# A change to a kernel

A Trainium2 kernel in raw Bass. Each change is traced through the code before it is run; then its result is given, and at the end why.

## The inputs

From the reference program:

~~~python
D_MODEL = 1024
BATCH = 1
SEQ = 256
DEPTH = 2
CHUNK = 64
Q_BLOCK = 128
A_HEADS = 8
A_HEAD_DIM = 64
A_WIDTH = A_HEADS * A_HEAD_DIM
IDX_HEADS = 8
IDX_DIM = 64
TOPK_MAX = 256
B_HEADS = 8
B_Q_LORA = 384
B_KV_LORA = 256
B_NOPE = 64
B_ROPE = 32
B_QK = B_NOPE + B_ROPE
B_V = 64
B_WIDTH = B_HEADS * B_V
ROPE_BASE = 10000.0
REL_BUCKETS = 32
REL_MAX_DIST = 128
D_FF = 2816
CONV_W = 3
EPS = 1e-6
IN_SIZES = (A_WIDTH, A_WIDTH, A_WIDTH,
            IDX_HEADS * IDX_DIM, IDX_DIM, IDX_HEADS,
            B_Q_LORA, B_KV_LORA, B_ROPE,
            D_MODEL, D_MODEL)
IN_COLS = 3 * A_WIDTH + IDX_HEADS * IDX_DIM + IDX_DIM + IDX_HEADS + B_Q_LORA + B_KV_LORA + B_ROPE + 2 * D_MODEL
DEPTH_2 = 1
CTX_LEN = 256
GRID_W = 64
H_A = 4
DK_A = 128
DV_A = 128
C_A = H_A * DV_A
SHORT_CONV = 5
H_B = 8
N_B = 64
C_B = H_B * N_B
LORA_W = 64
LORA_A = 64
LORA_G = 128
A_COLS = 4 * C_A + 4 * H_A
B_COLS = 3 * C_B + 2 * LORA_W + 2 * LORA_A + LORA_G
N_GROUPS = 4
EXPERTS_PER_GROUP = 8
def setup_inputs(seed=0):
    out = dict(first_inputs(seed))
    for name, value in second_inputs(seed + 1).items():
        if name != "x":
            out[name + "_2"] = value
    return out
def setup_inputs(seed=0):
    import zlib
    import numpy as np
    out = dict(_drawn_inputs(seed))
    spreads = {}
    factors = {'rel_bias': 2.832,
     'a_q_norm': 8.0,
     'a_k_norm': 6.389,
     'b_cq_norm': 8.0,
     'b_ckv_norm': 7.262,
     'b_q_norm': 8.0,
     'b_k_norm': 8.0,
     'b_gate': 8.0,
     'conv_b': 3.935,
     'c_ctx_2': 23.728,
     'ada_b_2': 6.837,
     'norm_mix_g_2': 5.797,
     'norm_ffn_g_2': 23.212,
     'gdn_a_log_2': 4.444,
     'gdn_onorm_g_2': 49.494,
     'rwkv_w2_2': 36.0,
     'rwkv_a0_2': 8.0,
     'rwkv_a2_2': 3.142,
     'rwkv_k_k_2': 53.176,
     'rwkv_k_a_2': 6.174,
     'rwkv_lnx_g_2': 64.0,
     'rwkv_lnx_b_2': 200.0,
     'router_grp_b_2': 200.0,
     'router_exp_b_2': 64.0,
     'ctx_2': 8.0,
     'rwkv_w0_2': 8.0}
    for name, (base, spread) in spreads.items():
        noise = np.random.default_rng([zlib.crc32(name.encode()), seed]).standard_normal(out[name].shape)
        drawn = base * np.exp(spread * noise) if base else spread * noise
        out[name] = __import__('jax').numpy.asarray(drawn.astype(out[name].dtype))
    for name, factor in factors.items():
        out[name] = (out[name] * factor).astype(out[name].dtype)
    return out
~~~

## The kernel

This version passes the check below. Parts that the changes do not touch are left out, as marked.

~~~python
import math
from contextlib import ExitStack
from itertools import chain, zip_longest
import concourse.bass as bass
import numpy as np
from concourse import mybir
ALU = mybir.AluOpType
ACT_F = mybir.ActivationFunctionType
AX = mybir.AxisListType.X
F32 = mybir.dt.float32
U8 = mybir.dt.uint8
P = 128
D = 1024
KD = D // P
S = 256
TT = S // P
DEPTH = 2
HEADS = 8
HD = 64
TOPK = 64
QK_B = 96
# ... lines 22 to 30 left out
Z_QA, Z_KA, Z_VA, Z_QI, Z_KI, Z_WI, Z_CQ, Z_CKV, Z_KR, Z_GA, Z_GB = (
# ... lines 32 to 36 left out
N_EXP = 32
CH = 64
# ... lines 39 to 56 left out
def offsets(parts):
    out, at = {}, 0
    for name, n in parts:
# ... lines 60 to 109 left out
        before = (s < t) if d == 0 else (s > t)
# ... lines 111 to 141 left out
class Count:
# ... lines 143 to 145 left out
        self.bank = 0
    def of(self, name):
        return {"pe": self.pe, "dve": self.dve, "act": self.act, "pool": self.pool}[name]
class Carve:
    def __init__(self, base, at=0):
        self.base, self.at = base, at
    def __call__(self, *dims):
        n = int(np.prod(dims))
        out = self.base[:, self.at:self.at + n]
        self.at += n
        assert self.at <= self.base.shape[1], (self.at, self.base.shape)
# ... lines 157 to 164 left out
def build(nc, stream, experts_in, experts_out, cols, rows, k1, k2, lora, x_in, ctx_in, rel_bias, out):
    sizes = slab_sizes()
    starts = np.concatenate([[0], np.cumsum(sizes)]).tolist()
    with ExitStack() as ctx:
        def sb(name, shape, dt=F32):
            return ctx.enter_context(nc.sbuf_tensor(name, shape, dt))
        def sem(name):
            return ctx.enter_context(nc.semaphore(name))
# ... lines 173 to 179 left out
        pair = [ctx.enter_context(nc.psum_tensor(f"pair{i}", [P, 2, 512], F32)) for i in range(4)]
        bank = [pair[i // 2][:, i % 2, :] for i in range(8)]
# ... lines 182 to 203 left out
        pe_done, dve_done, act_done, pool_done = sem("pe_done"), sem("dve_done"), sem("act_done"), sem("pool_done")
        dve_link, act_link, pool_link = sem("dve_link"), sem("act_link"), sem("pool_link")
# ... lines 206 to 208 left out
        def program(PE=None, DVE=None, ACT=None, POOL=None, SP=None):
            c = Count()
            links = {"dve": 0, "act": 0, "pool": 0}
            bank_free = [None] * 8
            done = {"pe": pe_done, "dve": dve_done, "act": act_done, "pool": pool_done}
            def link(ins):
                if DVE:
                    links["dve"] += 1
                    ins.then_inc(dve_link, 1)
                    DVE.wait_ge(dve_link, links["dve"])
                if ACT:
                    links["act"] += 1
                    ins.then_inc(act_link, 1)
                    ACT.wait_ge(act_link, links["act"])
                if POOL:
                    links["pool"] += 1
                    ins.then_inc(pool_link, 1)
                    POOL.wait_ge(pool_link, links["pool"])
            def settle(eng):
                for name in ("pe", "dve", "act", "pool"):
                    if c.of(name):
                        eng.wait_ge(done[name], c.of(name))
                if c.sp:
                    eng.wait_ge(loaded, 16 * c.sp)
            def take(b):
                if PE and bank_free[b]:
                    PE.wait_ge(done[bank_free[b][0]], bank_free[b][1])
                return bank[b]
# ... lines 237 to 248 left out
            slot_of = {g: n for n, g in enumerate(fetched[:NEXP_SLOT])}
# ... lines 250 to 253 left out
            for n, g in enumerate(fetched):
# ... lines 255 to 317 left out
            def read_out(b, fn_act=None, fn_dve=None):
                m = c.pe
                if fn_act:
# ... lines 321 to 324 left out
                    bank_free[b] = ("act", c.act)
                else:
# ... lines 327 to 330 left out
                    bank_free[b] = ("dve", c.dve)
# ... lines 332 to 336 left out
            def same_half(u):
                h = 4 * (u // 2) + u % 2
                return HD * (u % 2), (h, h + 2)
            tt = nc.vector.tensor_tensor
            mm = nc.tensor.matmul
            copy_act = lambda dst, src: nc.scalar.activation(dst, src, ACT_F.Copy)
            in_columns = lambda a: a.rearrange("p h n -> p (h n)")
            turn_blocks = lambda dst, src: nc.vector.transpose(in_columns(dst), in_columns(src))
            def pe_after(fn, *marks):
                if PE:
                    for who, n in marks:
                        PE.wait_ge(done[who], n)
                    fn().then_inc(pe_done, 1)
                c.pe += 1
                return "pe", c.pe
            def dve_after(fn, *marks):
                if DVE:
                    for who, n in marks:
                        DVE.wait_ge(done[who], n)
                    fn().then_inc(dve_done, 1)
                c.dve += 1
                return "dve", c.dve
# ... lines 359 to 372 left out
            def out_act(b, fn, *marks):
                bank_free[b] = act_after(fn, *marks)
                return bank_free[b]
            def out_dve(b, fn, *marks):
                bank_free[b] = dve_after(fn, *marks)
                return bank_free[b]
# ... lines 379 to 390 left out
            bias = get(TT, HEADS, S)
            gate_bias = get(2 * D)
            kbT = get(HEADS, S)
            qaT, kaT, kiT = get(4, S), get(4, S), get(1, S)
            qb_at = get.at
            qiT, sq = get(4, S), get(1024)
            qbT = Carve(arena, qb_at)(HEADS, S)
            cqT, ckvT = get(3, S), get(2, S)
            kv = get(TT, D)
            kb = get(TT, HEADS, QK_B)
            score, selm = get(TT, S), get(TT, S)
            yT = [get(4, S), get(4, S)]
            kidup = get(TT, 2, HD)
# ... lines 404 to 432 left out
            small = Carve(kc2, K2A["all"])
            states = [small(4, CH) for _ in range(2)]
            def k2a(name, n=P, at=0):
                return kc2[:, K2A[name] + at:K2A[name] + at + n]
            def row(name, n=512, at=0):
                return rw[:, ROW[name] + at:ROW[name] + at + n]
            hid = z.rearrange("p a b -> p (a b)")[:, 0:FT * S].rearrange("p (a b) -> p a b", a=FT)
            xn = work.rearrange("p (m d) -> p m d", m=TT)
            flat_rel = rel.rearrange("p a h s -> p (a h s)")
            pr = [flat_rel[:, 512 * i:512 * i + 512].rearrange("p (h s) -> p h s", h=2) for i in range(2)]
            pT = [flat_rel[:, 1024 + 512 * i:1536 + 512 * i] for i in range(2)]
            if SP:
                x_rows = x_in.rearrange("b (m p) d -> p (b m) d", p=P)
                SP.dma_start(x[:, 0, :], x_rows[:, 0, :]).then_inc(x_full[0], 16)
                SP.dma_start(ident, k1[:, 0:P]).then_inc(turn_full, 16)
                SP.dma_start(cc[:, :], cols).then_inc(turn_full, 16)
                SP.dma_start(x[:, 1, :], x_rows[:, 1, :]).then_inc(x_full[1], 16)
            load_slab(0)
            if SP:
                SP.dma_start(ss[0:32, 40:40 + HEADS], rel_bias).then_inc(loaded, 16)
                SP.dma_start(kc[:, P:K1["flip"]], k1[:, P:K1["flip"]]).then_inc(loaded, 16)
# ... lines 454 to 463 left out
            def modulation_products(j, b):
                g, part = divmod(j, 4)
                w = open_slab()
                if part == 0:
                    take(b)
                def products():
# ... lines 470 to 475 left out
                p = pe_after(products, *conds_mark)
                close_slab()
                if part == 3:
                    return act_after(lambda: copy_act(mrow, bank[b][:, :]), p)
            def modulation_columns(g, b, a_row):
# ... lines 481 to 485 left out
                out_dve(b, lambda: tt(mod[:, 16 * g:16 * g + 16, :].rearrange("p (q t) w -> p q t w", q=4),
# ... lines 487 to 489 left out
            def row_norm(m, *marks, src=None, dst=None, at=0):
                s1 = ss[:, at + m:at + m + 1]
                src, dst = (x, xn) if src is None else (src, dst)
                def squares():
                    link(nc.scalar.activation(dst[:, m, :], src[:, m, :], ACT_F.Square, accum_out=s1))
                    return copy_act(dst[:, m, 0:1], dst[:, m, 0:1])
# ... lines 496 to 502 left out
            def context_rows(mark):
# ... lines 504 to 524 left out
                for m in range(TT):
                    normed_ctx = row_norm(m, mark, src=ctx_sb, dst=ctx_n, at=4)
                    yield
                    for e in range(2):
                        take(7)
# ... lines 530 to 535 left out
                        def columns_out():
                            for i in range(4):
# ... lines 538 to 540 left out
                                last = (nc.scalar.activation(o, v, ACT_F.Identity, scale=g, bias=s) if e
                                        else nc.vector.tensor_scalar(o, v, g, s, ALU.mult, ALU.add))
                            return last
                        ctx_turned.append((out_act if e else out_dve)(7, columns_out, p, m_gain))
                        yield
            cleared, ctx_turned = [], []
            def turn_rows_to(dst, src, m, by_act_first, norm_col, *marks, which=None, banks=None, at=0, shift_at=0):
                banks = banks or ((0, 1) if m == 0 else (2, 3))
                out = []
                for b in banks:
                    take(b)
# ... lines 552 to 557 left out
                for e in range(2):
                    b = banks[e]
                    on_act = (e == 0) == by_act_first
                    def columns_out():
                        for i in range(4):
                            k = 4 * (i // 2) + 2 * e + i % 2
                            o, v = dst[:, k, at + m * P:at + (m + 1) * P], bank[b][:, P * i:P * i + P]
                            if which is not None:
                                g, s = gain[:, k, which:which + 1], mod[:, shift_at + k, which:which + 1]
                                last = (nc.scalar.activation(o, v, ACT_F.Identity, scale=g, bias=s) if on_act
                                        else nc.vector.tensor_scalar(o, v, g, s, ALU.mult, ALU.add))
                            elif norm_col is None:
                                last = copy_act(o, v) if on_act else nc.vector.tensor_copy(o, v)
# ... lines 571 to 575 left out
                    out.append((out_act if on_act else out_dve)(b, columns_out, p))
                return out
            def turn_jobs(jobs, banks, by_act_first, *marks):
                out = []
                for g in range(0, len(jobs), 2):
                    group, b = jobs[g:g + 2], banks[(g // 2) % len(banks)]
                    take(b)
                    def turn_all():
                        for j, (src, dst, n, scale) in enumerate(group):
# ... lines 585 to 590 left out
                    def columns_out():
                        for j, (src, dst, n, scale) in enumerate(group):
                            v = bank[b][0:n, j * TT * P:(j + 1) * TT * P]
                            if on_act:
                                last = (copy_act(dst, v) if scale is None
# ... lines 596 to 600 left out
                    out.append((out_act if on_act else out_dve)(b, columns_out, p))
# ... lines 602 to 629 left out
            def seen(m):
                return P * (m + 1)
# ... lines 632 to 642 left out
            def bias_rows():
# ... lines 644 to 646 left out
                take(5)
                p = pe_after(lambda: mm(bank[5][0:HEADS, 0:2 * S - 1], ss[0:32, 40:40 + HEADS],
                                        kc[0:32, K1["bucket"]:K1["bucket"] + 2 * S - 1], start=True, stop=True))
                m_rows = out_act(5, lambda: copy_act(rows_sb[0:HEADS, 0:2 * S - 1], bank[5][0:HEADS, 0:2 * S - 1]), p)
# ... lines 651 to 661 left out
            for l in range(DEPTH):
# ... lines 663 to 669 left out
                z_mark, gate_added = {}, None
                if l == 0:
                    turned = {0: first_turn(0, 0)}
                def z_half(s, m, w):
# ... lines 674 to 677 left out
                    take(b)
# ... lines 679 to 681 left out
                    for j, k in enumerate(K_ORDER):
# ... lines 683 to 691 left out
                    z_mark[s, m] = out_act(b, lambda: copy_act(z[:, m, 512 * s:512 * s + n], bank[b][:, 0:n]), ("pe", c.pe))
                    lo, hi = max(512 * s, Z_GA), 512 * s + n
                    if lo < hi:
                        gate_added = pool_after(lambda: nc.gpsimd.tensor_tensor(
                            z[:, m, lo:hi], z[:, m, lo:hi], gate_bias[:, lo - Z_GA:hi - Z_GA], ALU.add), z_mark[s, m])
# ... lines 697 to 704 left out
                blk = lambda base, n=P: (lambda m: z[:, m, base:base + n])
# ... lines 706 to 718 left out
                z45 = [z_mark[s, m] for s in (4, 5) for m in range(TT)]
                a_low = head_roots(lowrank, 2, head_sums(lowrank, 2, *z45))
                m_low = head_scales(lowrank, 2, a_low)
                def doubled():
                    for m in range(TT):
                        last = nc.gpsimd.tensor_copy(kidup[:, m, :, :], z[:, m, Z_KI:Z_KI + HD].unsqueeze(1)
                                                     .to_broadcast([P, 2, HD]))
                    return last
                g_dup = pool_after(doubled, *z45)
                def index_weights():
                    for m in range(TT):
                        last = nc.vector.tensor_scalar(wi[:, m, :], z[:, m, Z_WI:Z_WI + HEADS],
                                                       HEADS ** -0.5 * HD ** -0.5, None, ALU.mult)
# ... lines 732 to 734 left out
                if l == 0:
                    if PE:
                        PE.wait_ge(falling_full, 16 * (TT + 1))
                    bias_marks = []
                    for m in range(TT):
                        for h in range(0, HEADS, 2):
                            b = (h // 2) % 4
                            take(b)
                            turned_bias = bank[b][:, 0:2 * seen(m)].rearrange("p (h s) -> p h s", h=2)
                            p = pe_after(lambda: mm(turned_bias, flip, falling[:, m, h:h + 2, 0:seen(m)], start=True, stop=True))
                            o = bias[:, m, h:h + 2, 0:seen(m)]
                            if b % 2:
                                bias_marks.append(out_act(b, lambda: copy_act(o, turned_bias), p))
                            else:
                                bias_marks.append(out_dve(b, lambda: nc.vector.tensor_copy(o, turned_bias), p))
                modulation_products(4 * l, 5)
                z3 = [z_mark[3, m] for m in range(TT)]
                cols_up = turn_jobs([(blk(Z_QI + P * i), qiT[:, i, :], P, None) for i in range(4)]
                                    + [(lambda m: kidup[:, m, :, :].rearrange("p a b -> p (a b)"), kiT[:, 0, :], P, None)]
# ... lines 754 to 756 left out
                def up_products(left, kt, n, out_):
                    w = open_slab()
                    for m in range(TT):
                        for h0 in range(0, n, 512):
# ... lines 761 to 763 left out
                            take(b)
                            def products():
# ... lines 766 to 769 left out
                            p = pe_after(products, *cols_up)
                            upped.append(out_act(b, lambda: copy_act(out_[:, m, h0:h0 + nn], bank[b][:, 0:nn]), p))
                    close_slab()
                upped = []
                z_slab(0)
                index_used = {}
                for i in range(2 * 4):
                    m, u = divmod(i, 4)
                    base, heads = same_half(u)
# ... lines 779 to 791 stand in the diff
                    def add_heads():
                        for j, h in enumerate(heads):
                            if h == 0:
                                link(nc.vector.tensor_scalar(scores, r[:, j, :], wi[:, m, h:h + 1], None, ALU.mult))
                            elif j == 0:
                                link(nc.vector.scalar_tensor_tensor(scores, r[:, j, :], wi[:, m, h:h + 1], scores,
                                                                    ALU.mult, ALU.add))
                            else:
# ... lines 800 to 802 left out
                    index_used[i] = dve_after(add_heads, a, m_wi if i == 0 else index_used[i - 1])
                up_products(cqT, 3, 768, uqz)
                up_products(ckvT, 2, 1024, kv)
                def select():
                    shown = [score[:, m, 0:seen(m)] for m in range(TT)]
                    for m in range(TT):
                        hidden = kc[:, K1["hidden"] + m * S:K1["hidden"] + m * S + seen(m)]
# ... lines 810 to 817 left out
                    for m in range(TT):
                        last = nc.vector.tensor_scalar(selm[:, m, 0:seen(m)], shown[m], TAKEN / 2, HIDDEN,
                                                       ALU.is_gt, ALU.mult)
                    return last
                m_sel = dve_after(select, index_used[7])
                def rotate():
                    for m in range(TT):
                        qv = uqz[:, m, :].rearrange("p (h d) -> p h d", d=QK_B)
                        kr = z[:, m, Z_KR:Z_KR + ROPE].unsqueeze(1)
                        for v, base, h in ((qv, 64, HEADS), (kr, 0, 1)):
                            cs = kc[:, K1["cos"] + 16 * m:K1["cos"] + 16 * m + 16].unsqueeze(1).to_broadcast([P, h, 16])
                            sn = kc[:, K1["sin"] + 16 * m:K1["sin"] + 16 * m + 16].unsqueeze(1).to_broadcast([P, h, 16])
                            x1, x2 = v[:, :, base:base + 16], v[:, :, base + 16:base + 32]
# ... lines 831 to 837 left out
                        kvm = kv[:, m, :].rearrange("p (h d) -> p h d", d=P)
                        nc.vector.tensor_copy(kb[:, m, :, 0:HD], kvm[:, :, 0:HD])
                        last = nc.vector.tensor_copy(kb[:, m, :, HD:QK_B], kr.to_broadcast([P, HEADS, ROPE]))
                    return last
                m_rot = dve_after(rotate, *upped, *z45, m_low)
                latent = [(v, HEADS, QK_B) for m in range(TT)
                          for v in (uqz[:, m, :].rearrange("p (h d) -> p h d", d=QK_B), kb[:, m, :, :])]
# ... lines 845 to 849 left out
                plain = [(z[:, m, 0:1024].rearrange("p (h d) -> p h d", d=HD), 16, HD) for m in range(TT)]
                d_qk = head_sums(plain, 8, *[z_mark[s, m] for s in (0, 1) for m in range(TT)], m_lat)
                z_slab(2)
                a_qk = head_roots(plain, 8, d_qk)
                modulation_products(4 * l + 2, 5)
                m_qk = head_scales(plain, 8, a_qk)
                latent_up = turn_jobs([(lambda m, i=i: uqz[:, m, QK_B * i:QK_B * i + QK_B], qbT[0:QK_B, i, :], QK_B,
                                        col(f"bq{l}")[0:QK_B]) for i in range(HEADS)]
                                      + [(lambda m, i=i: kb[:, m, i, :], kbT[0:QK_B, i, :], QK_B, col(f"bk{l}")[0:QK_B])
                                         for i in range(HEADS)], (0, 1, 2, 3, 4), l == 0, m_lat, a_qk)
                plain_up = turn_jobs([(blk(Z_QA + P * i), qaT[:, i, :], P, col(f"aq{l}")) for i in range(4)]
                                     + [(blk(Z_KA + P * i), kaT[:, i, :], P, col(f"ak{l}")) for i in range(4)],
# ... lines 862 to 892 stand in the diff
                            mask = kc[:, K1["hidden"] + m * S:K1["hidden"] + m * S + n]
                            link(nc.vector.scalar_tensor_tensor(p, lg, QK_B ** -0.5,
                                                                mask.unsqueeze(1).to_broadcast([P, 2, n]),
# ... lines 896 to 902 stand in the diff
                                                        accum_out=mx[:, 2 + i % 2, j:j + 1])
                        return last
                    prob_m[i] = act_after(exps, m_shift)
                def normalise(i):
                    br, m, u = units[i]
                    n, parts = seen(m), m + 1
                    p = pr[i % 2][:, :, 0:n]
                    def divided():
                        link(nc.vector.reciprocal(mx[:, 2 + i % 2, :], mx[:, 2 + i % 2, :]))
                        return tt(p, p, mx[:, 2 + i % 2, :].unsqueeze(2).to_broadcast([P, 2, n]), ALU.mult)
                    m_div = dve_after(divided, prob_m[i])
                    b = 2 + i % 2
                    take(b)
                    def turn_probs():
                        for j in range(2):
                            for k in range(parts):
                                at = (parts * j + k) * P
                                last = nc.tensor.transpose(bank[b][:, at:at + P], p[:, j, k * P:(k + 1) * P], ident)
                        return last
                    turned_m[i] = pe_after(turn_probs, m_div)
                    copied_m[i] = out_act(b, lambda: copy_act(pT[i % 2][:, 0:2 * n], bank[b][:, 0:2 * n]), turned_m[i],
# ... lines 924 to 945 stand in the diff
                        for m in range(TT):
                            yield from z_half(s, m, w)
                            if m == TT - 1:
                                close_slab()
                            yield
                y_out = {}
                fill = gate_slabs()
                logits(0)
                modulation_columns(l, 4, a_row)
                for i in range(len(units) + 2):
                    if i + 1 < len(units):
                        logits(i + 1)
                    next(fill, None)
                    if i < len(units):
                        softmax(i)
                    if 1 <= i <= len(units):
                        normalise(i - 1)
                    if i >= 2:
                        weigh(i - 2)
                all_of(fill)
                gated = {}
                for m in range(TT):
                    for br, at in ((0, Z_GA), (1, Z_GB)):
                        g = z[:, m, at:at + D]
                        gated[br, m] = act_after(lambda: nc.scalar.activation(g, g, ACT_F.Sigmoid), gate_added)
                merged, merged_m = xn, {}
                def gated_products(br, m, w):
                    for h0 in (0, 512):
                        b = turn()
                        take(b)
                        def products():
                            for k in range(4):
                                last = mm(bank[b][:, :], yT[br][:, k, m * P:(m + 1) * P], w[:, k * D + h0:k * D + h0 + 512],
                                          start=(k == 0), stop=(k == 3))
                            return last
                        p = pe_after(products, y_out[br])
                        g = z[:, m, (Z_GA, Z_GB)[br] + h0:(Z_GA, Z_GB)[br] + h0 + 512]
                        o = merged[:, m, h0:h0 + 512]
                        def weighted():
                            if br == 0:
# ... lines 986 to 988 left out
                        merged_m[m] = out_dve(b, weighted, p, gated[br, m])
# ... lines 990 to 995 left out
                turn_merged = lambda m: turn_rows_to(hT, merged[:, m, :], m, l == 0, None, merged_m[m], z_mark[9, 1])
# ... lines 997 to 1000 left out
                def add_x(b, m, h, *marks):
                    o = x[:, m, 512 * h:512 * h + 512]
                    return out_dve(b, lambda: tt(o, o, bank[b][:, :], ALU.add), *marks)
                for m in range(TT):
                    for h in range(2):
                        b = 4 + 2 * m + h
                        take(b)
                        def products():
# ... lines 1009 to 1012 left out
                        p = pe_after(products, *turned[m])
# ... lines 1014 to 1023 left out
                def up_tile(i, w, b, t0, t1, *marks):
                    def products():
# ... lines 1026 to 1031 left out
                    return pe_after(products, *marks)
                up_bank = lambda i: (4 + i) % 7
                w = open_slab()
                for i in range(2):
                    take(up_bank(i))
# ... lines 1037 to 1039 left out
                for i in range(FT):
# ... lines 1041 to 1043 left out
                    else:
                        if i % 2 == 0:
                            w = open_slab()
                        take(b)
# ... lines 1048 to 1052 left out
                    def first_tap():
                        for j in range(2):
                            last = nc.scalar.activation(o[:, j, :], bank[b][:, j * S:(j + 1) * S], ACT_F.Identity,
                                                        scale=tap(2, j), bias=tap(3, j))
# ... lines 1057 to 1068 left out
                    d = out_dve(b, other_taps, a)
# ... lines 1070 to 1080 left out
                for b in down_bank:
                    take(b)
# ... lines 1083 to 1120 left out
            heads = lambda a: a.rearrange("p (h d) -> p h d", d=CH)
# ... lines 1122 to 1125 left out
            def project(T, s, w):
# ... lines 1127 to 1129 left out
                take(b)
                def products():
# ... lines 1132 to 1135 left out
                p = pe_after(products, *(ctx_turned if T < 2 else [m_uC]))
                o, v = bc[:, T, at:at + n], bank[b][:, 0:n]
                if b % 2:
                    part_mark[T, s] = out_act(b, lambda: copy_act(o, v), p)
                else:
                    part_mark[T, s] = out_dve(b, lambda: nc.vector.tensor_copy(o, v), p)
            def shift(s, seqs=(0, 1)):
                at = PARTS[s][0]
                for seq in seqs:
                    n = used_columns(s, seq)
                    both = []
                    for i in range(2):
                        b = turn(4)
                        both.append(b)
                        take(b)
                        def products():
# ... lines 1152 to 1154 left out
                        p = pe_after(products, part_mark[2 * seq, s], part_mark[2 * seq + 1, s])
                    for i in range(2):
# ... lines 1157 to 1161 left out
                        shifted[s] = out_dve(b, add_shift, p)
                    yield
            shifted = {}
# ... lines 1165 to 1222 left out
            a_low = act_after(squash, shifted[3])
# ... lines 1224 to 1229 left out
            m_keysums = dve_after(key_sums, shifted[1], *cleared)
# ... lines 1231 to 1235 left out
            for T in range(T2):
                b = 4 + T
                take(b)
# ... lines 1239 to 1245 left out
                def low_out():
                    last = copy_act(flat(loT[:, T, :, :]), bank[b][:, 0:2 * P])
                    return copy_act(gT[:, T - 2, :], bank[b][:, 2 * P:3 * P]) if T >= 2 else last
                low_turned.append(out_act(b, low_out, p))
# ... lines 1250 to 1268 left out
            half = [slice(0, CH), slice(CH, P)]
# ... lines 1270 to 1274 left out
            def chain_unit(n, d):
# ... lines 1276 to 1278 left out
                pr = pair[d]
                by_head = pr.rearrange("p g (i w n) -> p (g i) w n", i=4, w=2)
                by_chunk = pr.rearrange("p c (i w n) -> p c i w n", i=4, w=2)
                full = [pr[:, b, :].rearrange("p (h n) -> p h n", n=CH) for b in range(2)]
# ... lines 1283 to 1286 left out
                v, bb, kd, aa = [heads(a) for a in (bc[:, T, 1024:1536], bbs[par][d], kds[par][d], aas[par][d])]
                head_of = lambda q: 2 * (q % 4) + q // 4
                mask = lambda name: by8(k2a(f"{name}{d}", CH))
                ready, before = prepared[n, d], step_end.get((n - 1, d), (shifted[0], shifted[2]))
# ... lines 1291 to 1331 left out
                m_av = act_after(lambda: copy_act(av, full[1]), p_av)
                m_xt = m_av
                for level in range(1, LEVELS):
# ... lines 1335 to 1337 left out
                    if level < LEVELS - 1:
                        p = pe_after(lambda: in_chunk(full[0], Xt, Y), m_y, m_xt)
                        m_x = act_after(lambda: copy_act(X, full[0]), p)
                        m_xt = dve_after(lambda: turn_blocks(Xt, X), m_x)
                    else:
                        p = pe_after(lambda: in_chunk(full[1], Y, Xt), m_y, m_xt)
                        m_xt = act_after(lambda: copy_act(Xt, full[1]), p)
# ... lines 1345 to 1354 left out
                m_wt = act_after(lambda: copy_act(Wt, by_chunk[:, :, :, 0, :]), p_wt)
                yield
                moved = pr[:, 1, :].rearrange("p (w i n) -> p w i n", w=2, i=4)[:, 0, :, :]
# ... lines 1358 to 1363 left out
                def values():
# ... lines 1365 to 1369 left out
                p = pe_after(values, m_wt)
# ... lines 1371 to 1430 left out
            def prep_unit(n, d):
# ... lines 1432 to 1446 left out
                def unit_keys():
                    link(nc.gpsimd.tensor_tensor(kk, k, row("k_k"), ALU.mult))
                    return nc.gpsimd.tensor_tensor(heads(kk), heads(kk), rsk[:, T, :].unsqueeze(2).to_broadcast([P, RH, CH]),
# ... lines 1450 to 1518 left out
                a_at = act_after(lambda: copy_act(flat(aTs[par][d]), b1[:, :]), p)
                m_rt = ()
                if late:
                    m_rt = (act_after(lambda: copy_act(flat(rTs[par][d]), b0[:, :]), p),)
# ... lines 1523 to 1525 left out
                if late:
                    def bonus_sum():
                        if step == 0:
                            return nc.vector.tensor_reduce(bonus[:, T - 2, :], heads(rkk), AX, ALU.add)
                        link(nc.vector.tensor_reduce(bonus_add[:, d, :], heads(rkk), AX, ALU.add))
# ... lines 1531 to 1537 left out
                a_bt = act_after(lambda: copy_act(bTs[d], b0[:, :].rearrange("p (a b) -> p a b", a=4)), p, *used)
# ... lines 1539 to 1557 left out
            bt, gt, soft, rest, lg = [mid(T2, 8) for _ in range(5)]
# ... lines 1559 to 1597 left out
            def finish_tile(m):
# ... lines 1599 to 1605 left out
                def centre():
# ... lines 1607 to 1609 left out
                    link(tt(heads(room), ym, ym, ALU.mult))
                    link(nc.vector.tensor_reduce(var, heads(room), AX, ALU.add))
# ... lines 1612 to 1615 left out
                def finish_y():
# ... lines 1617 to 1620 left out
                    link(tt(heads(room), heads(bc[:, 2 + m, 1024:1536]), wide(bonus[:, m, :]), ALU.mult))
# ... lines 1622 to 1631 left out
                def columns_out():
                    for i in range(4):
                        o = ybT[:, i, :].rearrange("p (r w) -> p w r", w=64)[:, 32 * m:32 * m + 32, :]
                        last = copy_act(o, bk_[:, P * i:P * i + P].rearrange("p (w r) -> p w r", r=4))
# ... lines 1636 to 1644 left out
            def project(j, w):
                nonlocal zz_mark
                i, b = CONV_ORDER[j], CONV_BANKS[j % 3]
                def products():
                    for n, (k, part) in enumerate(K_BACK):
# ... lines 1650 to 1660 left out
                p = pe_after(products, *(prepared_all if j < 2 else rwkv_end if j == 2 else [out_of[CONV_ORDER[j - 3]]]))
                if i < 12:
                    f = first_token(i) // S
                    out_of[i] = act_after(lambda: copy_act(
# ... lines 1665 to 1670 left out
            def taps(i):
# ... lines 1672 to 1682 left out
                def smooth():
                    here = slice(first_token(i), T2 * P)
# ... lines 1685 to 1697 left out
            def convolve():
                for j, i in enumerate(CONV_ORDER):
# ... lines 1700 to 1719 left out
            def gates():
# ... lines 1721 to 1741 left out
                def log1p():
# ... lines 1743 to 1746 left out
                    link(nc.vector.tensor_scalar(lg, rest, 1.0 / 17, None, ALU.mult))
                    for n in (15, 13, 11, 9, 7, 5, 3):
                        link(nc.vector.scalar_tensor_tensor(lg, lg, 1.0 / n, rest, ALU.add, ALU.mult))
                    link(nc.vector.scalar_tensor_tensor(lg, lg, 1.0, soft, ALU.add, ALU.mult))
                    link(nc.vector.tensor_scalar(lg, lg, 2.0, None, ALU.mult))
                    link(nc.vector.scalar_tensor_tensor(gt, gt, 0.0, lg, ALU.max, ALU.add))
# ... lines 1753 to 1760 left out
                for d, o in enumerate((bk4, bk5)):
                    p = pe_after(lambda: turn_rows(o, gt, d), m_gt)
                    turned.append(act_after(lambda: copy_act(gcr[0:4, d, :], o[0:4, :]), p))
                def running(d):
                    n, nb = T2 * P, T2 * P // 16
                    reset, reset_b = k2n("reset16", n)[0:4, :], k2n("reset4", nb)[0:4, :]
                    way = slice(None, None, 1 if d == 0 else -1)
# ... lines 1768 to 1774 left out
                    here, prev = (slice(1, 4), slice(0, 3)) if d == 0 else (slice(0, 3), slice(1, 4))
# ... lines 1776 to 1828 left out
                for d, o in enumerate((bk4, bk5)):
                    p = pe_after(lambda: turn_rows(o, bk, d), m_order)
                    gates_end.append(act_after(lambda: copy_act(btr[0:4, d, :], o[0:4, :]), p))
# ... lines 1832 to 1867 left out
            def tokens(T, c_):
                return slice(P * T + CH * c_, P * T + CH * c_ + CH)
# ... lines 1870 to 1875 left out
            def turn_tiles():
# ... lines 1877 to 1879 left out
                for T in range(T2):
                    tk = slice(P * T, P * T + P)
# ... lines 1882 to 1889 left out
                    a_v = act_after(lambda: copy_act(cv[:, 8:12, tk], four(bv)), p)
# ... lines 1891 to 1899 left out
            def spread_rows(units, *into):
                for q, d, h, T in units:
# ... lines 1902 to 1932 left out
            def inverse(n):
# ... lines 1934 to 1936 left out
                units = units_of(n)
                if not late:
                    p = pe_after(lambda: spread_rows(units, (A, gcr), (B, btr)),
# ... lines 1940 to 1951 left out
                def products():
                    for q, d, h, T in units:
# ... lines 1954 to 1956 left out
                    if late:
                        for q, d, h, T in units:
# ... lines 1959 to 1962 left out
                p = pe_after(products, m_diff, *([m_beta] if late else []), *conv_end, *stream_free.get(n - 2, ()))
# ... lines 1964 to 2012 left out
            def recur(n, d):
# ... lines 2014 to 2021 left out
                def values():
# ... lines 2023 to 2127 left out
            def output_norm(m):
                om = oy[:, m, :, :]
                of = om.rearrange("p h n -> p (h n)")
# ... lines 2131 to 2186 left out
            def gated2(which, m, w):
                yt = (yaT, ybT)[which]
                for h0 in (0, 512):
                    b = turn()
                    take(b)
                    def products():
# ... lines 2193 to 2223 left out
            for m in range(TT):
                for h in range(2):
                    b = 4 + 2 * m + h
                    take(b)
                    def products():
# ... lines 2229 to 2242 left out
            def router(m):
                b = 4 + m
                take(b)
                def products():
# ... lines 2247 to 2275 left out
            count, ends, base, extra, extra_end, extra_at, over_by = [scratch(N_EXP) for _ in range(7)]
# ... lines 2277 to 2758 left out
~~~

## The check

Each version is built for the chip and then run in the instruction-level simulator with its race detector on. The run must end, and the outputs must be finite and agree with the reference within bounds. A version can fail by a data race, a semaphore race, a deadlock, NaN or inf, wrong values, a read of memory that it has not written, or a refusal by the build. The simulator fills memory that was never written with NaN and refuses most reads of bytes that still belong to an earlier tile. The race detector takes semaphore waits and drains, with what follows from them, as order. Queue order serves between TensorE's matmuls and transposes, except in the row-tile case below; on another engine it does not order a compute instruction's write after an earlier compute instruction's read, whatever the distance. It also counts as data races, when nothing orders them, two engines on one PSUM bank and 32-partition quadrant, reads included; two matmuls from different row tiles of one tiling mode into one bank and quadrant; and two Pool instructions in which different Q7 cores both read or both write the same 16 partitions, the cores being counted from each operand's start partition. A wait on an engine's compute instruction covers its earlier compute instructions. Most reads of SBUF or PSUM bytes last written under another tensor's name are refused, padding included.

## Change 1, to the kernel above

~~~diff
--- before.py
+++ after.py
@@ -779,13 +779,18 @@
                     b = i % 4
                     r = rel[:, i % 4, :, 0:seen(m)]
                     scores = score[:, m, 0:seen(m)]
-                    take(b)
-                    def index_products():
-                        for j, h in enumerate(heads):
-                            last = mm(bank[b][:, j * seen(m):(j + 1) * seen(m)], qiT[base:base + HD, h // 2, m * P:(m + 1) * P],
-                                      kiT[base:base + HD, 0, 0:seen(m)], start=True, stop=True)
-                        return last
-                    p = pe_after(index_products, *cols_up)
+                    if i % 2 == 0:
+                        take(b)
+                        take(b + 1)
+                        def index_products():
+                            for j in range(2):
+                                for v in range(2):
+                                    at, of = same_half(u + v)
+                                    last = mm(bank[b + v][:, j * seen(m):(j + 1) * seen(m)],
+                                              qiT[at:at + HD, of[j] // 2, m * P:(m + 1) * P],
+                                              kiT[at:at + HD, 0, 0:seen(m)], start=True, stop=True)
+                            return last
+                        p = pe_after(index_products, *cols_up)
                     a = out_act(b, lambda: nc.scalar.activation(r, bank[b][:, 0:2 * seen(m)].rearrange("p (h s) -> p h s", h=2),
                                                                   ACT_F.Relu),
                                 p, *(bias_marks if i < 4 else [index_used[i - 4]]))
@@ -862,31 +867,33 @@
                                      (0, 1, 2, 3), l == 1, m_qk)
                 a_row = modulation_products(4 * l + 3, 5)
                 bank_free[5] = a_row
-                logits_m, prob_m, turned_m, copied_m, outs_m = {}, {}, {}, {}, {}
+                logits_m, prob_m, turned_m, copied_m, outs_m, shifted_m = {}, {}, {}, {}, {}, {}
                 units = [(br, m, u) for br in range(2) for m in range(TT) for u in range(4)]
+                def logits_of(i):
+                    return pair[0][:, :, S * (i % 2):S * (i % 2) + seen(units[i][1])]
                 def logits(i):
                     br, m, u = units[i]
-                    base, heads = same_half(u)
-                    b = i % 2
-                    take(b)
+                    if i < 2:
+                        take(0)
+                        take(1)
                     def products():
-                        for j, h in enumerate(heads):
+                        for j in range(2):
                             if br == 0:
-                                q, k = qaT[base:base + HD, h // 2, m * P:(m + 1) * P], kaT[base:base + HD, h // 2, 0:seen(m)]
+                                d = slice(HD * j, HD * j + HD)
+                                q, k = qaT[d, u, m * P:(m + 1) * P], kaT[d, u, 0:seen(m)]
                             else:
-                                q, k = qbT[0:QK_B, h, m * P:(m + 1) * P], kbT[0:QK_B, h, 0:seen(m)]
-                            last = mm(bank[b][:, j * seen(m):(j + 1) * seen(m)], q, k, start=True, stop=True)
+                                q, k = qbT[0:QK_B, 2 * u + j, m * P:(m + 1) * P], kbT[0:QK_B, 2 * u + j, 0:seen(m)]
+                            last = mm(logits_of(i)[:, j, :], q, k, start=True, stop=True)
                         return last
-                    logits_m[i] = pe_after(products, *(plain_up + latent_up if i == 0 else []))
+                    logits_m[i] = pe_after(products, *(plain_up + latent_up if i == 0 else [shifted_m[i - 2]] if i >= 2 else []))
                 def softmax(i):
                     br, m, u = units[i]
-                    base, heads = same_half(u)
                     n = seen(m)
-                    p, b = pr[i % 2][:, :, 0:n], i % 2
+                    p = pr[i % 2][:, :, 0:n]
                     def shifted():
-                        lg = bank[b][:, 0:2 * n].rearrange("p (h s) -> p h s", h=2)
+                        lg = logits_of(i)
                         if br == 0:
-                            link(nc.vector.scalar_tensor_tensor(p, lg, HD ** -0.5, bias[:, m, heads[0]:heads[1] + 1:2, 0:n],
+                            link(nc.vector.scalar_tensor_tensor(p, lg, HD ** -0.5, bias[:, m, 2 * u:2 * u + 2, 0:n],
                                                                 ALU.mult, ALU.add))
                             link(tt(p, p, selm[:, m, 0:n].unsqueeze(1).to_broadcast([P, 2, n]), ALU.add))
                         else:
@@ -896,7 +903,8 @@
                                                                 ALU.mult, ALU.add))
                         link(nc.vector.tensor_reduce(mx[:, i % 2, :], p, AX, ALU.max))
                         return nc.vector.tensor_scalar(mx[:, i % 2, :], mx[:, i % 2, :], -1.0, None, ALU.mult)
-                    m_shift = out_dve(b, shifted, logits_m[i], *([turned_m[i - 2]] if i >= 2 else [m_sel, *bias_marks]))
+                    m_shift = dve_after(shifted, logits_m[i], *([turned_m[i - 2]] if i >= 2 else [m_sel, *bias_marks]))
+                    shifted_m[i] = bank_free[0] = bank_free[1] = m_shift
                     def exps():
                         for j in range(2):
                             last = nc.scalar.activation(p[:, j, :], p[:, j, :], ACT_F.Exp, bias=mx[:, i % 2, j:j + 1],
@@ -924,22 +932,19 @@
                                           *([outs_m[i - 2]] if i >= 2 else [index_used[7]]))
                 def weigh(i):
                     br, m, u = units[i]
-                    base, heads = same_half(u)
                     b, parts = 4 + i % 2, m + 1
                     take(b)
                     def products():
-                        for j, h in enumerate(heads):
-                            for k in range(parts):
-                                at = (parts * j + k) * P
+                        for k in range(parts):
+                            for j in range(2):
+                                at, h = (parts * j + k) * P, 2 * u + j
                                 v = (z[:, k, Z_VA + HD * h:Z_VA + HD * (h + 1)] if br == 0
                                      else kv[:, k, P * h + HD:P * (h + 1)])
-                                last = mm(bank[b][base:base + HD, j * P:(j + 1) * P], v,
+                                last = mm(bank[b][HD * j:HD * j + HD, 0:P], v,
                                           pT[i % 2][:, at:at + P], start=(k == 0), stop=(k == parts - 1))
                         return last
                     outs_m[i] = pe_after(products, copied_m[i], *([z_mark[2, 0], z_mark[2, 1]] if i == 0 else []))
-                    y_out[br] = out_act(b, lambda: copy_act(
-                        yT[br][base:base + HD, heads[0] // 2:heads[0] // 2 + 2, m * P:(m + 1) * P],
-                        bank[b][base:base + HD, 0:2 * P].rearrange("p (a b) -> p a b", a=2)), outs_m[i])
+                    y_out[br] = out_act(b, lambda: copy_act(yT[br][:, u, m * P:(m + 1) * P], bank[b][:, 0:P]), outs_m[i])
                 def gate_slabs():
                     for s in (6, 7, 8, 9):
                         w = open_slab()
~~~

### Trace

1. The hunks, in order.
 - Index hunk: for even `i` one PE group fills `bank[b]` and `bank[b + 1]`, `b` in {0, 2}, and `p` is shared by `i` and `i + 1`.
 - Logits hunk: `logits_of(i)` is `pair[0][:, :, S*(i%2) : S*(i%2)+seen]`, banks 0 and 1 both. `take` runs only for `i < 2`; later trips wait on `shifted_m[i - 2]`. Heads become `2u + j`.
 - Softmax hunk: DVE reads `logits_of(i)`, bias heads become `2u:2u+2`, and `dve_after` sets `shifted_m[i]`, `bank_free[0]` and `bank_free[1]`.
 - Weigh hunk: the k loop is now outer, outputs go to partitions `64j..64j+63`, columns 0:128 of bank 4 + i%2, with one full-height copy into `yT[br][:, u, ...]`.

2. Index products. i=0: m=0, u=0, b=0. v=0 gives `same_half(0)` = (0, (0, 2)), so rows 0-63 write bank 0. v=1 gives (64, (1, 3)), so rows 64-127 write bank 1. The two row tiles write different banks, which suits the rule on row tiles. i=1 has b=1 and reads bank 1 under the same `p`, which covers the whole group. i=2: b=2, u=2, banks 2 and 3. i=4: m=1, `take(0)` and `take(1)` wait for the Relu readers of i=0 and i=1. i=6 does likewise for banks 2 and 3. Column use is 2·256 = 512 fp32, one bank. Does the late binding of `b` hurt? `pe_after` calls `fn()` at once, so no. `r` is still protected by `index_used[i - 4]`. This hunk holds.

3. Head layout in logits. The old form put head h at partition 64·(h%2), block h//2. The new h = 2u + j gives partition 64j, block u, matching `qaT[d, u, ...]`. The bias slice `2u:2u+2` selects the same two heads. For br=1, `qbT[0:96, 2u+j]` is indexed by head directly. Values agree.

4. PE against PE in logits. For br=0, j=0 (rows 0-63) writes bank 0 and j=1 (rows 64-127) writes bank 1, for every i. So one bank always gets one row tile while br=0. At i=8 the 96-row operands reach banks 0 and 1 after i=7's 64-row tiles; that is a different tiling mode, not two row tiles of one mode. Each matmul is `start=True, stop=True`, so bits cleared in the other column half do not alter finished data. No fault between matmuls.

5. PE against DVE in logits: does anything keep logits(i+1) off banks 0 and 1 while softmax(i) reads them? Column halves differ (0:seen and 256:256+seen), but the bank is the unit. The Trainium skill's PSUM page says that two engines in one bank and quadrant collide even on disjoint columns, and that the guard must go by bank and quadrant.
 First trip, emission order:
 - `logits(0)` writes banks 0 and 1 from column 0, with mark N.
 - `modulation_columns(l, 4, a_row)` follows; its visible output concerns bank 4.
 - loop i=0: `logits(1)` calls `take(0)`, `take(1)`. At that moment `bank_free[0]` still names an earlier user, since softmax(0) has not been emitted. Its marks tuple is empty because i=1 is neither 0 nor >= 2. It writes banks 0 and 1 from column 256.
 - `softmax(0)`: DVE waits `logits_m[0]`, `m_sel` and `bias_marks`, then its first instruction reads `lg`, banks 0 and 1, all partitions.
 DVE needs only mark N; `logits(1)` carries a later mark and no DVE wait on softmax(0). Neither is ordered before the other.

6. Could an implied wait close it? DVE may have waited on a modulation mark for PE, but any such mark precedes `logits(1)` on the PE queue. The `fill` step is `next(fill, None)` after `logits(1)`; some of its lines are left out, and its visible copies go to ACT (`z_half` uses `out_act`), with `pool_after` for the gate. None gives DVE a PE mark past `logits(1)` in the printed lines.

7. A later trip, which does not rest on those fillers at the start. Loop i=1: `logits(2)` waits `shifted_m[0]`. `softmax(1)` on DVE waits `logits_m[1]` plus the initial marks (i < 2), and stands behind shifted(0) on DVE. So once shifted(0) finishes, PE may write bank 0 and 1 columns from 0 for unit 2 while DVE reads columns from 256 of the same banks for unit 1. The code thus releases both together.
 Middle, loop i=8: `logits(9)` waits `shifted_m[7]`; `softmax(8)` waits `logits_m[8]` and `turned_m[6]`. `turn_probs` for unit 6 was issued in loop i=7, before `logits(9)`, so it does not order DVE after logits(9).
 Last, loop i=14: `logits(15)` waits `shifted_m[13]`; `softmax(14)` waits `logits_m[14]` and `turned_m[12]`. Open again. At i=15 there is no next logits.

8. What was removed: previously unit i lived wholly in bank i%2, so logits(i+1) and shifted(i) were in different banks, and `take(b)` for unit i+1 waited for unit i-1's reader. The new `shifted_m[i - 2]` in `logits(i)` keeps that distance of two, though the bank is now shared at distance one. The columns themselves are guarded; the bank is not.

9. Two-bank read by DVE: `[P, 2, n]` with a step of 512 inside `pair[0]` stays in one tensor, and partitions come from dim 0. It is a single PSUM input beside SBUF operands. Legal.

10. Weigh. j=0 writes partitions 0-63 (quadrants 0, 1), j=1 writes 64-127 (quadrants 2, 3) of one bank. The two accumulation groups are now open together: k=0 j=0, k=0 j=1, k=1 j=0, k=1 j=1. Do their `start` flags clear each other? The zero region covers only the written quadrants, so they do not. Both use K=128, so there are no separate row tiles. `at` = (parts·j + k)·128 matches `turn_probs`. The copy reads 128 × 128, all written, and head 2u+j lands at partition 64j, block u of `yT`, as before.

11. No wait is left unsatisfiable: `logits(i)` waits `shifted_m[i-2]`, whose own inputs are earlier PE marks. Values would be right if the accesses were ordered.

12. Weighing: the arithmetic, the row tiles and the weigh groups hold. The one fault is the unordered PE write and DVE read on banks 0 and 1 in every trip up to the next-to-last, first between `logits(1)` and `softmax(0)`. A race detector that counts two engines on one bank and quadrant should report it before any value is compared.

Verdict before the run: it fails with a data race (chance of passing: 4 in 100).

### Result

The version failed with a data race.

~~~text
PsumBankConflict: PSUM bank conflict (core 0): DVE READ(pair0) and the earlier PE WRITE(pair0) both use PSUM bank 0, partitions 0-31, and nothing orders them: the earlier instruction is PE instruction #264 and engine DVE is only synchronized with PE instructions through #263.
Prior Instruction I-3672 :  PE Matmult wait:S[act_done]>=51 out=[dt.float32@pair0_set+256:[[1024, 128], [1, 128]]] in=[dt.float32@arena_set+9984:[[40512, 64], [1, 128]], dt.float32@arena_set+8960:[[40512, 64], [1, 128]]] start_tensor_calc=True stop_tensor_calc=True tile_size=(64, 128) tile_position=(0, 0) 
Current Instruction I-12710 : DVE TensorScalarPtr wait:S[act_done]>=20 out=[dt.float32@arena_set+21672:[[40512, 128], [256, 2], [1, 128]]] in=[dt.float32@pair0_set:[[1024, 128], [512, 2], [1, 128]], 0.125, dt.float32@arena_set+512:[[40512, 128], [256, 2], [1, 128]]] op0=AluOpType.mult reverse0=False op1=AluOpType.add reverse1=False apply_transpose=False is_tensor_scalar_addr=False is_scalar_tensor_tensor=True is_tensor_tensor_scan=False negate_second_output=False  update:S[dve_link]++1
~~~

## Trying a fix

Step 5 found this: PE #264 is `logits(1)` writing `pair0` from column 256, DVE is synchronized through #263, and `shifted` reads bank 0. Repair: each `logits` must wait for the previous unit's DVE read, so `softmax(i)` must be emitted before `logits(i + 1)`; the paired row tiles stay.

~~~diff
--- before.py
+++ after.py
@@ -886,5 +886,5 @@
                             last = mm(logits_of(i)[:, j, :], q, k, start=True, stop=True)
                         return last
-                    logits_m[i] = pe_after(products, *(plain_up + latent_up if i == 0 else [shifted_m[i - 2]] if i >= 2 else []))
+                    logits_m[i] = pe_after(products, *(plain_up + latent_up if i == 0 else [shifted_m[i - 1]]))
                 def softmax(i):
                     br, m, u = units[i]
@@ -959,9 +959,9 @@
                 modulation_columns(l, 4, a_row)
                 for i in range(len(units) + 2):
-                    if i + 1 < len(units):
-                        logits(i + 1)
                     next(fill, None)
                     if i < len(units):
                         softmax(i)
+                    if i + 1 < len(units):
+                        logits(i + 1)
                     if 1 <= i <= len(units):
                         normalise(i - 1)
~~~

DVE waits for `logits_m[i]`, and PE then waits for `shifted_m[i]` before it writes banks 0 and 1 for unit i + 1, so both directions are ordered. Every wait names a mark already emitted, so no cycle arises. ACT and DVE keep their emission order; only the gate products move ahead of `logits(i + 1)` on PE. The remaining risk lies in left-out lines and in a fault of the index or weigh hunk that the race hid. Chance of passing: 87 in 100.

The patched version passed the check.

The run confirms that waiting for the previous unit's `shifted` orders the shared banks; the patched version was not run on a chip. The patch cures the fault. It gives up the overlap of `logits(i + 1)` with `shifted(i)`, and the mark even covers the reduction after the PSUM read. "must wait for the previous unit's DVE read" holds only while all units share banks 0 and 1: a separate pair of banks for each of two neighbouring units would keep distance two sufficient. One bank for each would not do with the paired row tiles, since two row tiles would then write one bank and quadrant. The forecast names its reliance on left-out lines.

## Why change 1 failed

The rule that decides the case is that two engines may not be unordered on one PSUM bank and 32-partition quadrant, even on disjoint columns. The check states it, and so does the Trainium skill's PSUM page. Before the change, `b = i % 2` put neighbouring units in different banks, and `take(b)` made unit i wait for the reader of unit i - 2.

A chip would be harmed too if the accesses overlap: the page reports `PSUM_COLLISION` and wrong reads even on disjoint columns. This kernel was not run on one.

The trace in hindsight. The forecast of the trace was right, and steps 5 and 7 decided it and hold. Units 2, 9 and 15 wait for `shifted_m` of 0, 7 and 13, as step 7 says. One phrase is false: step 12 says "every trip up to the next-to-last", but the loop makes `len(units) + 2` = 18 trips, and by step 7's own count the exposed ones are 0 to 14. Step 11 is incomplete where it calls the inputs of `shifted` earlier PE marks: units 0 and 1 also wait for `m_sel` and `bias_marks`. Those are emitted earlier too, so its conclusion stands. Step 6 rested partly on left-out lines of `z_half` and the filler; the result settles that doubt for the first pair. The failing run stopped at that pair, so it did not show the later trips of step 7 as faults. The patched version keeps the grouped index products of step 2 and the weigh hunk of step 10, and it passed with both.

To carry over. When a change spreads double-buffered PSUM results over shared banks and keeps them apart by column only, compare each unit's writer with the neighbouring unit's reader by bank and quadrant. A wait at distance two no longer suffices unless something else orders the next unit's write and the present unit's read.
